# A change to a kernel

A Trainium2 kernel in Tile for eight cores. Each change is traced through the code before it is run; then its result is given, and at the end why.

## The inputs

From the reference program:

~~~python
D_MODEL = 1024
BATCH = 1
SEQ = 2048
DEPTH = 1
DEC_BATCH = 1
DEC_SEQ = 1024
PAST_LEN = 128
CONV_WIDTH = 512
CONV_KERNEL = 31
N_HEADS = 4
HEAD_DIM = 64
V_DIM = 2 * HEAD_DIM
ATTN_WIDTH = N_HEADS * V_DIM
QK_WIDTH = N_HEADS * 2 * HEAD_DIM
ROPE_THETA = 10000.0
Q_BLOCK = 128
ALPHA = (2.0 * DEPTH) ** 0.25
BETA = (8.0 * DEPTH) ** -0.25
LN_EPS = 1e-5
SPLIT_SIZES = (CONV_WIDTH, CONV_WIDTH, CONV_WIDTH,
               QK_WIDTH, QK_WIDTH, ATTN_WIDTH,
               ATTN_WIDTH,
               D_MODEL, D_MODEL)
IN_WIDTH = sum(SPLIT_SIZES)
SPLIT_POINTS = tuple(int(v) for v in np.cumsum(SPLIT_SIZES)[:-1])
kernel_name = "hybrid_conformer_diffattn_encoder"
_first_inputs = setup_float32
_narrow_inputs = setup_float32
~~~

The reference program's inputs, by name, type and shape, before any split over the cores:

~~~text
x_prompt: bfloat16 [1, 2048, 1024]
x_sample: bfloat16 [1, 1024, 1024]
w_in: bfloat16 [1, 1024, 5632]
b_in: bfloat16 [1, 5632]
conv_dw: bfloat16 [1, 31, 512]
conv_dw_b: bfloat16 [1, 512]
conv_ln_g: bfloat16 [1, 512]
conv_ln_b: bfloat16 [1, 512]
w_conv_proj: bfloat16 [1, 512, 1024]
b_conv_proj: bfloat16 [1, 1024]
lam_q1: bfloat16 [1, 64]
lam_k1: bfloat16 [1, 64]
lam_q2: bfloat16 [1, 64]
lam_k2: bfloat16 [1, 64]
subln_g: bfloat16 [1, 128]
w_attn_o: bfloat16 [1, 512, 1024]
w_out: bfloat16 [1, 1024, 1024]
b_out: bfloat16 [1, 1024]
ln_g: bfloat16 [1, 1024]
ln_b: bfloat16 [1, 1024]
~~~

## The kernel

This version passes the check below. Parts that the changes do not touch are left out, as marked.

~~~python
import math
import ml_dtypes
import numpy as np
import concourse.bass as bass
from concourse import mybir
from concourse.libnrt import PhysicalAddress, get_dma_mask_from_physical
from concourse.libnrt_rust import logical_to_physical_core_id
BF = mybir.dt.bfloat16
F32 = mybir.dt.float32
I32 = mybir.dt.int32
AF = mybir.ActivationFunctionType
ALU = mybir.AluOpType
X = mybir.AxisListType.X
NC = 8
SEQ, DSEQ, D = 2048, 1024, 1024
SP, SS = SEQ // NC, DSEQ // NC
T = SP + SS
HALO = 15
TH = T + 4 * HALO
TAPS = 31
CW = SP + 2 * HALO + SS + 2 * HALO
CN = CW - 2 * HALO
ALPHA = 2.0 ** 0.25
LAM_INIT = 0.2
EPS = 1e-5
OSC = 2.0 ** -20
OCLAMP = 3.0e19 * OSC
SSQ_MAX = 3.4028234663852886e38 * OSC * OSC
GROUPS = [list(range(8))]
C_GA, C_GB, C_CG, C_Q, C_K, C_V, C_AG, C_MC, C_MA = 0, 512, 1024, 1536, 2048, 2560, 3072, 3584, 4608
B_DWB, B_LNG, B_LNB, B_CP, B_SUB = 44, 48, 52, 56, 64
KS = 4 * SS
V1 = 4 * 129
VS = V1 + 4
ARMS = 512
SAFE = 64.0 * 60.0 * 60.0
def input_shard_spec():
    return {}
def _tables():
    bf = ml_dtypes.bfloat16
    inv = 1.0 / np.power(10000.0, np.arange(0, 64, 2, dtype=np.float32) / 64.0)
    inv128 = np.tile(inv, 4)
    tab = np.zeros((NC, 128, 2 * T + 64), dtype=np.float32)
    for r in range(NC):
        pos = np.concatenate([r * SP + np.arange(SP), r * SS + np.arange(SS)]).astype(np.float32)
        ang = inv128[:, None] * pos[None, :]
        tab[r, :, 0:T] = np.cos(ang)
        tab[r, :, T:2 * T] = np.sin(ang)
# ... lines 49 to 67 left out
def kernel(tc, ins, outs):
# ... lines 69 to 72 left out
    pid = nc.sync.partition_id()
    w_in = ins["w_in"][0]
    import contextlib
    with contextlib.ExitStack() as st:
        st.enter_context(tc.manual_schedule())
        def sbp(name, bufs=1):
            return st.enter_context(tc.sbuf_pool(name=name, bufs=bufs))
        cp = sbp("cp")
        wp = sbp("wp", 4)
        ep = sbp("ep", 4)
        tp = sbp("tp", 2)
# ... lines 84 to 88 left out
        def gt(dt=F32, n=512):
            k = mode[1][mode[0] % len(mode[1])]
            mode[0] += 1
            if k == "o":
                return pso.tile([128, n], dt, name="o")
            if k == "s":
                w = pss.tile([128, 2 * n], dt, name="s")
                return w[:, 0:n]
            return pg.tile([128, n], dt, name="g")
        xp, xs = ins["x_prompt"][0], ins["x_sample"][0]
        cst = cp.tile([128, 4, 128], BF, name="cst")
        nc.scalar.dma_start(out=cst[:], in_=cst_d[:])
        ident, perm, bones, omean = cst[:, 0, :], cst[:, 1, :], cst[:, 2, :], cst[:, 3, :]
        def wload(c0, q=None, parts=1):
            t = wp.tile([128, 8, 512], BF, name="w")
            src = w_in[:, c0:c0 + 512].rearrange("(a p) f -> p a f", p=128)
            n = 512 // parts
            for i in range(parts):
                (q or nc.sync).dma_start(out=t[:, :, i * n:(i + 1) * n], in_=src[:, :, i * n:(i + 1) * n])
            return t
        w_gb = wp.tile([128, 8, 512], BF, name="w")
        gsrc = w_in[:, C_GB:C_GB + 512].rearrange("(a p) f -> p a f", p=128)
        xn = cp.tile([128, 3, D], BF, name="xn")
        xh = ep.tile([128, D], BF, name="e")
# ... lines 113 to 122 left out
        brow = cp.tile([128, 128], BF, name="brow")
        nc.vector.memset(brow[:], 0.0)
        def rowload(r0, ap, n):
            nc.gpsimd.dma_start(out=brow[r0:r0 + n, :], in_=ap.rearrange("(n p) -> n p", p=128))
# ... lines 127 to 132 left out
        cdw = cp.tile([TAPS, 512], BF, name="cdw")
        nc.gpsimd.dma_start(out=cdw[:], in_=ins["conv_dw"][0])
        w_ga = wload(C_GA)
        tab = cp.tile([128, 2 * T + 64], BF, name="tab")
# ... lines 137 to 140 left out
        bcst = cp.tile([128, 512 + 3 * D], BF, name="bcst")
        nc.sync.dma_start(out=bcst[:, 0:512], in_=ins["b_in"][0, C_V:C_V + 512].partition_broadcast(128))
        lamv = cp.tile([128, 4, 64], BF, name="lamv")
        for i, n in enumerate(("lam_q1", "lam_k1", "lam_q2", "lam_k2")):
            nc.sync.dma_start(out=lamv[:, i, :], in_=ins[n][0].partition_broadcast(128))
        xT = cp.tile([128, 8, TH], BF, name="xT")
# ... lines 147 to 155 left out
        bT = cp.tile([128, 128], F32, name="bT")
# ... lines 157 to 159 left out
        bTh = cp.tile([128, 128], F32, name="bTh")
        nc.vector.tensor_scalar(bTh[:], in0=bT[:], scalar1=0.5, scalar2=None, op0=ALU.mult)
        cw = cp.tile([128, 4, 32], F32, name="cw")
# ... lines 163 to 166 left out
        agsc = cp.tile([128, 1], F32, name="agsc")
        nc.vector.tensor_scalar(agsc[:], in0=bT[:, B_SUB:B_SUB + 1], scalar1=0.5 * (1.0 - LAM_INIT), scalar2=None, op0=ALU.mult)
        agb = cp.tile([128, 4], F32, name="agb")
        nc.vector.tensor_scalar(agb[:], in0=bT[:, C_AG // 128:C_AG // 128 + 4], scalar1=agsc[:], scalar2=None, op0=ALU.mult)
        cgb = cp.tile([128, 4], F32, name="cgb")
        nc.vector.tensor_scalar(cgb[:], in0=bT[:, C_CG // 128:C_CG // 128 + 4], scalar1=0.25, scalar2=None, op0=ALU.mult)
        mhalf = cp.tile([128, 1], F32, name="mhalf")
        nc.gpsimd.memset(mhalf[:], -0.5)
        def lam_setup():
            lp = sp_.tile([128, 2, 64], F32, name="lp", bufs=1)
            nc.vector.tensor_tensor(lp[:, 0, :], lamv[:, 0, :], lamv[:, 1, :], op=ALU.mult)
            nc.vector.tensor_tensor(lp[:, 1, :], lamv[:, 2, :], lamv[:, 3, :], op=ALU.mult)
            ls = sp_.tile([128, 2], F32, name="ls")
            nc.vector.tensor_reduce(ls[:], in_=lp[:], axis=X, op=ALU.add)
            le = sp_.tile([128, 2], F32, name="le")
            nc.scalar.activation(out=le[:], in_=ls[:], func=AF.Exp)
            nlam = cp.tile([128, 2], F32, name="nlam")
# ... lines 184 to 187 left out
        def proj(wt, j, n):
            ps = gt()
            for k in range(8):
                nc.tensor.matmul(ps[:, 0:n], lhsT=wt[:, k, j * 128:(j + 1) * 128], rhs=xT[:, k, 0:n], start=k == 0, stop=k == 7)
            return ps
        def bcol(c0, j):
            return c0 // 128 + j
        u = cp.tile([128, 4, CW], BF, name="u")
        uh = cp.tile([128, 4, 60], BF, name="uh")
        def glu(a):
            ps = proj(w_gb, a, TH)
            tb = tp.tile([128, 512], F32, name="tb")
            i = bcol(C_GB, a)
            nc.scalar.activation(out=tb[:, 0:TH], in_=ps[:, 0:TH], func=AF.Tanh, scale=0.5, bias=bTh[:, i:i + 1])
            ps = proj(w_ga, a, TH)
            av = tp.tile([128, 512], F32, name="av")
            i = bcol(C_GA, a)
            nc.scalar.activation(out=av[:, 0:TH], in_=ps[:, 0:TH], func=AF.Identity, scale=0.5, bias=bTh[:, i:i + 1])
            nc.vector.scalar_tensor_tensor(u[:, a, 15:15 + SP], in0=tb[:, 0:SP], scalar=1.0, in1=av[:, 0:SP], op0=ALU.add, op1=ALU.mult)
            nc.vector.scalar_tensor_tensor(u[:, a, 301:301 + SS], in0=tb[:, SP:T], scalar=1.0, in1=av[:, SP:T], op0=ALU.add, op1=ALU.mult)
            nc.vector.scalar_tensor_tensor(uh[:, a, :], in0=tb[:, T:TH], scalar=1.0, in1=av[:, T:TH], op0=ALU.add, op1=ALU.mult)
            for j, o in enumerate((0, 15 + SP, 30 + SP, 45 + SP + SS)):
                nc.gpsimd.tensor_tensor(u[:, a, o:o + 15], uh[:, a, j * 15:j * 15 + 15], msk[:, j * 15:j * 15 + 15], op=ALU.mult)
        accs = [tp.tile([128, CN], F32, name=f"acc{a}", bufs=1) for a in range(4)]
        def taps(eng, a):
            acc = accs[a]
            for j in range(TAPS):
                if j == 0:
                    eng.tensor_scalar(acc[:], in0=u[:, a, 0:CN], scalar1=cw[:, a, 0:1], scalar2=bT[:, B_DWB + a:B_DWB + a + 1], op0=ALU.mult, op1=ALU.add)
                else:
                    eng.scalar_tensor_tensor(acc[:], in0=u[:, a, j:j + CN], scalar=cw[:, a, j:j + 1], in1=acc[:], op0=ALU.mult, op1=ALU.add)
                yield
        def taps_pool(a):
            acc = accs[a]
            prs = {}
            def prod(j):
                if j < TAPS:
                    prs[j] = tp.tile([128, CN], F32, name="pr", bufs=3)
                    nc.scalar.activation(out=prs[j][:], in_=u[:, a, j:j + CN], func=AF.Copy, scale=cw[:, a, j:j + 1])
            nc.scalar.activation(out=acc[:], in_=u[:, a, 0:CN], func=AF.Identity, scale=cw[:, a, 0:1], bias=bT[:, B_DWB + a:B_DWB + a + 1])
            prod(1)
            yield
            for j in range(1, TAPS):
                prod(j + 1)
                nc.gpsimd.tensor_tensor(acc[:], acc[:], prs.pop(j)[:], op=ALU.add)
                yield
        vq, pq = [], []
        def run(q, n):
            while n and q:
                g = q.pop(0)
                try:
                    next(g)
                    q.append(g)
                    n -= 1
                except StopIteration:
                    pass
        def vec(n):
            run(vq, n)
        def pvec(n):
            run(pq, n)
        payk = cp.tile([128, 4 * SP], BF, name="payk")
        payv = cp.tile([128, 2 * V1], BF, name="payv")
        pays = cp.tile([128, KS + VS], BF, name="pays")
        qT = cp.tile([128, 4, T], BF, name="qT")
        qst = cp.tile([128, 4], F32, name="qst")
        kP = cp.tile([128, NC, 4 * SP], BF, name="kP")
        vP = cp.tile([128, NC, 2 * V1], BF, name="vP")
        kvS = cp.tile([128, NC, KS + VS], BF, name="kvS")
        pv3 = payv[:].rearrange("p (t h e) -> p t h e", t=2, h=4)
        ps3 = pays[:, KS:KS + V1].rearrange("p (h e) -> p h e", h=4)
        nc.gpsimd.memset(pv3[:, :, :, 128:129], 1.0)
        nc.gpsimd.memset(ps3[:, :, 128:129], 1.0)
        def rope(wt, c0, h, dst, stat):
            ps = proj(wt, h, T)
            kb = tp.tile([128, CN], BF, name="kb")
            i = bcol(c0, h)
            nc.scalar.activation(out=kb[:, 0:T], in_=ps[:, 0:T], func=AF.Identity, bias=bT[:, i:i + 1])
            t1 = tp.tile([128, CN], BF, name="t1")
            nc.vector.tensor_tensor(t1[:, 0:T], kb[:, 0:T], cosT, op=ALU.mult)
            yield
            ps2 = gt()
            nc.tensor.matmul(ps2[:, 0:T], lhsT=perm, rhs=kb[:, 0:T], start=True, stop=True)
            t2 = tp.tile([128, CN], BF, name="t2")
            nc.vector.tensor_tensor(t2[:, 0:T], ps2[:, 0:T], sinT, op=ALU.mult)
# ... lines 272 to 274 left out
            sq = tp.tile([128, CN], BF, name="sq")
# ... lines 276 to 278 left out
            ps4 = gt()
            nc.tensor.matmul(ps4[:, 0:T], lhsT=bones, rhs=sq[:, 0:T], start=True, stop=True)
            nc.vector.tensor_reduce(stat, in_=ps4[:, 0:T], axis=X, op=ALU.max)
            yield
        def vproj(t):
            ps = gt()
            for k in range(8):
                nc.tensor.matmul(ps[:], lhsT=xT[:, k, t * 128:(t + 1) * 128], rhs=w_v[:, k, :], start=k == 0, stop=k == 7)
            dst = pv3[:, t, :, 0:128] if t < 2 else ps3[:, :, 0:128]
            nc.vector.tensor_tensor(dst, ps[:].rearrange("p (h e) -> p h e", h=4), bcst[:, 0:512].rearrange("p (h e) -> p h e", h=4), op=ALU.add)
        kst = cp.tile([128, 4], F32, name="kst")
        for a in range(4):
            glu(a)
            if a == 0:
                pq.append(taps_pool(0))
            else:
                vq.append(taps(nc.vector, a))
                vec(4 if a < 3 else 1)
                pvec(3)
        w_q = wload(C_Q)
        w_cg = wload(C_CG)
        kr = []
        for h in range(4):
            kr.append(rope(w_k, C_K, h, [(payk[:, h * SP:(h + 1) * SP], 0, SP), (pays[:, h * SS:(h + 1) * SS], SP, SS)], kst[:, h:h + 1]))
            next(kr[h])
            if h >= 1:
                next(kr[h - 1])
            vec(1)
            pvec(1)
        w_ag = wload(C_AG)
        with tc.collective(replica_groups=GROUPS, shared_outs=[kP[:], vP[:], kvS[:]], sems=3) as cc:
            incs = []
            def bcast(n, o, i):
                incs.append(cc.remote_dma_broadcast_einops(o[:], i[:], remote_sem=cc.sems[n], repeat="R p f -> S p R f"))
            vproj(0)
            next(kr[3])
            vec(2)
            next(kr[0])
            next(kr[1])
            bcast(0, kP, payk)
            vproj(1)
            vec(2)
            bcast(1, vP, payv)
            next(kr[0])
            next(kr[1])
            next(kr[2])
            next(kr[3])
            vproj(2)
            vec(1)
            next(kr[2])
            next(kr[3])
            nc.vector.tensor_scalar(pays[:, KS + V1:KS + V1 + 4], in0=kst[:], scalar1=1.02, scalar2=None, op0=ALU.mult)
            bcast(2, kvS, pays)
            for n, o in enumerate((kP, vP, kvS)):
                cc.wait_inc(cc.sems[n], incs[n], acquire=[o[:]])
        wms = [wload(C_MC)]
        for i, n in enumerate(("b_out", "ln_g", "ln_b")):
            nc.sync.dma_start(out=bcst[:, 512 + i * D:512 + (i + 1) * D], in_=ins[n][0].partition_broadcast(128))
        b_out, ln_g, ln_b = (bcst[:, 512 + i * D:512 + (i + 1) * D] for i in range(3))
        qr = []
        for h in range(4):
            qr.append(rope(w_q, C_Q, h, [(qT[:, h, :], 0, T)], qst[:, h:h + 1]))
            next(qr[h])
            if h >= 1:
                next(qr[h - 1])
            vec(1)
            pvec(1)
        wms.append(wload(C_MC + 512))
        nlam = lam_setup()
        cg = cp.tile([128, 4, T], BF, name="cg")
        ag = cp.tile([128, 4, T], BF, name="ag")
        def gate(wt, c0, j, dst, hscale, hbias):
            ps = proj(wt, j, T)
            t = tp.tile([128, 512], F32, name="tb")
            i = bcol(c0, j)
            nc.scalar.activation(out=t[:, 0:T], in_=ps[:, 0:T], func=AF.Tanh, scale=0.5, bias=bTh[:, i:i + 1])
            hh = tp.tile([128, 512], F32, name="av")
            nc.scalar.activation(out=hh[:, 0:T], in_=ps[:, 0:T], func=AF.Identity, scale=hscale, bias=hbias)
            nc.vector.scalar_tensor_tensor(dst, in0=t[:, 0:T], scalar=1.0, in1=hh[:, 0:T], op0=ALU.add, op1=ALU.mult)
        sig = cp.tile([128, 16, T], BF, name="sig")
        oc = cp.tile([128, 3, 4, 128], F32, name="oc")
        ss = cp.tile([128, 3, 4], F32, name="ss")
        slow = cp.tile([128, 3, 4, 128], BF, name="slow")
        nc.gpsimd.memset(slow[:], 0.0)
        flagf = cp.tile([128, 1], F32, name="flagf")
        esc = cp.tile([128, 1], F32, name="esc")
        flagt = cp.tile([1, 1], I32, name="flagt")
        oT = cp.tile([128, 4, T], BF, name="oT")
        ones = cp.tile([1, 128], BF, name="ones")
        nc.gpsimd.memset(ones[:], 1.0)
        kP4 = kP[:].rearrange("p r (h t) -> p r h t", h=4)
        kS4 = kvS[:, :, 0:KS].rearrange("p r (h t) -> p r h t", h=4)
        vP5 = vP[:].rearrange("p r (t h e) -> p r t h e", t=2, h=4)
        vS5 = kvS[:, :, KS:KS + V1].rearrange("p r (t h e) -> p r t h e", t=1, h=4)
        kmb = sp_.tile([128, 1], BF, name="kmb")
        def flag1():
            km = sp_.tile([128, 4], F32, name="km")
            nc.vector.tensor_reduce(km[:], in_=kvS[:, :, KS + V1:KS + V1 + 4].rearrange("p r h -> p h r"), axis=X, op=ALU.max)
            nc.vector.tensor_tensor(km[:], km[:], qst[:], op=ALU.mult)
            km1 = sp_.tile([128, 1], F32, name="km1")
            nc.vector.tensor_reduce(km1[:], in_=km[:], axis=X, op=ALU.max)
            nc.vector.tensor_scalar(kmb[:], in0=km1[:], scalar1=1.02, scalar2=None, op0=ALU.mult)
        def flag2():
            psf = gt(BF, 1024)
            nc.tensor.transpose(psf[0:1, 0:128], kmb[:], ident)
            kmx = sp_.tile([1, 1], BF, name="kmx")
            nc.vector.tensor_reduce(kmx[:], in_=psf[0:1, 0:128], axis=X, op=ALU.max)
            nc.vector.tensor_scalar(flagt[:], in0=kmx[:], scalar1=SAFE, scalar2=None, op0=ALU.is_lt)
            psb = gt()
            nc.tensor.matmul(psb[:, 0:1], lhsT=ones[:], rhs=kmx[:], start=True, stop=True)
            nc.vector.tensor_scalar(flagf[:], in0=psb[:, 0:1], scalar1=SAFE, scalar2=None, op0=ALU.is_lt)
            nc.vector.tensor_scalar(esc[:], in0=flagf[:], scalar1=0.125, scalar2=None, op0=ALU.mult)
        def geom(prompt):
            nq = SP if prompt else SS
            k4, v5 = (kP4, vP5) if prompt else (kS4, vS5)
            return nq, 0 if prompt else SP, k4, v5, nq // 128, 512 // nq
        def evac(o, eng):
            oe = tp.tile([128, 258], F32, name="oe")
            (nc.scalar.copy if eng else nc.vector.tensor_copy)(oe[:], o[:, 0:258])
            return oe
        def normalize(oe, t, h):
            o2 = oe[:].rearrange("p (c e) -> p c e", c=2)
            r = sp_.tile([128, 2], F32, name="r")
            nc.vector.reciprocal(r[:].rearrange("p (c o) -> p c o", o=1), o2[:, :, 128:129])
            nc.vector.tensor_tensor(r[:], r[:], nlam[:], op=ALU.mult)
            tmp = sp_.tile([128, 128], F32, name="otmp", bufs=2)
            nc.vector.tensor_scalar(tmp[:], in0=o2[:, 1, 0:128], scalar1=r[:, 1:2], scalar2=None, op0=ALU.mult)
            nc.vector.scalar_tensor_tensor(oc[:, t, h, :], in0=o2[:, 0, 0:128], scalar=r[:, 0:1], in1=tmp[:], op0=ALU.mult, op1=ALU.add)
            nc.vector.tensor_scalar(oc[:, t, h, :], in0=oc[:, t, h, :], scalar1=OCLAMP, scalar2=-OCLAMP, op0=ALU.min, op1=ALU.max)
        def fin_sq(t0, t1, h):
            for t in range(t0, t1):
                sq = sp_.tile([128, 128], F32, name="osq", bufs=2)
                nc.scalar.activation(out=sq[:], in_=oc[:, t, h, :], func=AF.Square, accum_out=ss[:, t, h:h + 1])
        fins = {}
        def fin_stat(t0, t1, h):
            n = t1 - t0
            fin = sp_.tile([128, 2], F32, name="fin")
            rr = sp_.tile([128, 2], F32, name="rr")
            nc.vector.tensor_scalar(fin[:, 0:n], in0=ss[:, t0:t1, h], scalar1=SSQ_MAX, scalar2=None, op0=ALU.is_le)
            nc.vector.tensor_scalar(rr[:, 0:n], in0=ss[:, t0:t1, h], scalar1=1.0 / 128.0, scalar2=EPS * OSC * OSC, op0=ALU.mult, op1=ALU.add)
            nc.gpsimd.tensor_tensor(rr[:, 0:n], rr[:, 0:n], mhalf[:].to_broadcast([128, n]), op=ALU.pow)
            fins[0] = (fin, rr)
        def fin_on(t0, t1, h, fast=True):
            fin, rr = fins[0]
            n = t1 - t0
            if fast:
                nc.vector.scalar_tensor_tensor(rr[:, 0:n], in0=rr[:, 0:n], scalar=flagf[:], in1=fin[:, 0:n], op0=ALU.mult, op1=ALU.mult)
                on = tp.tile([128, 2, 128], BF, name="on")
            else:
                nc.vector.tensor_tensor(rr[:, 0:n], rr[:, 0:n], fin[:, 0:n], op=ALU.mult)
                on = slow[:, t0:t1, h, :]
            for t in range(t0, t1):
                nc.scalar.activation(out=on[:, t - t0, :], in_=oc[:, t, h, :], func=AF.Copy, scale=rr[:, t - t0:t - t0 + 1])
            fins[1] = on
        def fin_tr(t0, t1, h):
            on = fins[1]
            ps = gt()
            for t in range(t0, t1):
                o = ps[:, (t - t0) * 128:(t - t0 + 1) * 128]
                nc.tensor.matmul(o, lhsT=on[:, t - t0, :], rhs=ident, start=True, stop=False)
                nc.tensor.matmul(o, lhsT=slow[:, t, h, :], rhs=ident, start=False, stop=True)
            c = slice(t0 * 128, t1 * 128)
            nc.vector.tensor_tensor(oT[:, h, c], ps[:, 0:(t1 - t0) * 128], ag[:, h, c], op=ALU.mult)
        def fallback():
            flag = nc.values_load(flagt[0:1, 0:1], min_val=0, max_val=1)
            with tc.If(flag == 0):
                for prompt in (False, True):
                    nq, q0, k4, v5, nqt, per = geom(prompt)
                    nr = 4 // nqt
                    ng = NC // nr
                    t0 = 0 if prompt else 2
                    for h in range(4):
                        for qt in range(nqt):
                            o = pso.tile([128, 512], F32, name="o")
                            for c in range(2):
                                ch = slice(c * 64, c * 64 + 64)
                                lq = qT[ch, h, q0 + qt * 128:q0 + (qt + 1) * 128]
                                mx = sp_.tile([128, 4], F32, name="mx")
                                def scores(g):
                                    s = pg.tile([128, 512], F32, name="g")
                                    nc.tensor.matmul(s[:].rearrange("p (r t) -> p r t", r=nr), lhsT=lq, rhs=k4[ch, g * nr:(g + 1) * nr, h, :], start=True, stop=True)
                                    return s
                                for g in range(ng):
                                    s = scores(g)
                                    nc.vector.tensor_reduce(mx[:, g:g + 1], in_=s[:], axis=X, op=ALU.max)
                                nm = sp_.tile([128, 1], F32, name="nm")
                                nc.vector.tensor_reduce(nm[:], in_=mx[:, 0:ng], axis=X, op=ALU.max)
                                nc.vector.tensor_scalar(nm[:], in0=nm[:], scalar1=-0.125, scalar2=None, op0=ALU.mult)
                                for g in range(ng):
                                    s = scores(g)
                                    e = ep.tile([128, 2, 512], BF, name="e")
                                    nc.scalar.activation(out=e[:, 0, :], in_=s[:], func=AF.Exp, scale=0.125, bias=nm[:])
                                    pt = pg.tile([128, 1024], BF, name="g")
                                    for b in range(4):
                                        nc.tensor.transpose(pt[:, b * 128:(b + 1) * 128], e[:, 0, b * 128:(b + 1) * 128], ident)
                                    nc.vector.tensor_copy(e[:, 1, :], pt[:, 0:512])
                                    for b in range(4):
                                        r, tt = g * nr + b // nqt, b % nqt
                                        nc.tensor.matmul(o[:, c * 129:(c + 1) * 129], lhsT=e[:, 1, b * 128:(b + 1) * 128], rhs=v5[:, r, tt, h, :], start=c == 0 and g == 0 and b == 0, stop=c == 1 and g == ng - 1 and b == 3, skip_group_check=True)
                            normalize(evac(o, 0), t0 + qt, h)
                        fin_sq(t0, t0 + nqt, h)
                        fin_stat(t0, t0 + nqt, h)
                        fin_on(t0, t0 + nqt, h, fast=False)
        def xn_items():
            nc.gpsimd.tensor_scalar(b_out, in0=b_out, scalar1=1.0 / ALPHA, scalar2=None, op0=ALU.mult)
            yield
            for t in range(3):
                nc.gpsimd.tensor_tensor(xn[:, t, :], xn[:, t, :], b_out, op=ALU.add)
                yield
        pq.append(xn_items())
        for j in range(4):
# ... lines 490 to 495 left out
            elif j == 2:
                next(qr[0])
                next(qr[2])
            else:
                next(qr[1])
                next(qr[3])
            vec(2)
            pvec(1)
        wms.append(wload(C_MA))
        for j in range(4):
            gate(w_ag, C_AG, j, ag[:, j, :], agsc[:], agb[:, j:j + 1])
            if j == 0:
                next(qr[2])
            elif j == 1:
                next(qr[3])
            elif j == 2:
                flag1()
            else:
                flag2()
            vec(2)
            pvec(1)
        wms.append(wload(C_MA + 512))
        fallback()
        mode[1] = "g"
        mps = [None]
        def mgate_half(i):
            g = i // 2
            if i % 2 == 0:
                mps[0] = gt()
            ps = mps[0]
            for k in range(4 * (i % 2), 4 * (i % 2) + 4):
                nc.tensor.matmul(ps[:, 0:T], lhsT=wms[g // 4][:, k, (g % 4) * 128:(g % 4 + 1) * 128], rhs=xT[:, k, 0:T], start=k == 0, stop=k == 7)
            if i % 2 == 1:
                t = tp.tile([128, 512], F32, name="tb")
                c = bcol(C_MC, g)
                nc.scalar.activation(out=t[:, 0:T], in_=ps[:, 0:T], func=AF.Tanh, scale=0.5, bias=bTh[:, c:c + 1])
                nc.gpsimd.tensor_scalar(sig[:, g, :], in0=t[:, 0:T], scalar1=0.5, scalar2=0.5, op0=ALU.mult, op1=ALU.add)
        uf = u[:, :, 0:T]
        ln = {}
        def ln_copy():
            ln["cb"] = []
            for a in range(4):
                cb = tp.tile([128, CN], BF, name="t2" if a % 2 else "sq")
                nc.gpsimd.tensor_copy(cb[:], accs[a][:])
                ln["cb"].append(cb)
        def ln_mean():
            psm = gt()
            for a in range(4):
                nc.tensor.matmul(psm[:, 0:CN], lhsT=omean, rhs=ln["cb"][a][:], start=a == 0, stop=a == 3)
            mean = tp.tile([128, CN], F32, name="mean", bufs=1)
            nc.vector.tensor_copy(mean[:], psm[:, 0:CN])
            for a in range(4):
                nc.vector.tensor_tensor(accs[a][:], accs[a][:], mean[:], op=ALU.subtract)
        def ln_sq():
            ln["sq"] = []
            for a in range(4):
                sq = tp.tile([128, CN], BF, name="kb" if a % 2 else "t1")
                if a % 2:
                    nc.scalar.activation(out=sq[:], in_=accs[a][:], func=AF.Square)
                else:
                    nc.gpsimd.tensor_tensor(sq[:], accs[a][:], accs[a][:], op=ALU.mult)
                ln["sq"].append(sq)
        def ln_var():
            psv = gt()
            for s, o in enumerate((0, 128, SP + 30)):
                for a in range(4):
                    nc.tensor.matmul(psv[:, s:s + 1], lhsT=ln["sq"][a][:, o:o + 128], rhs=omean[:, 0:1], start=a == 0, stop=a == 3)
            rv = sp_.tile([128, 3], F32, name="rv")
            nc.vector.tensor_scalar(rv[:], in0=psv[:, 0:3], scalar1=EPS, scalar2=None, op0=ALU.add)
            nc.gpsimd.tensor_tensor(rv[:], rv[:], mhalf[:].to_broadcast([128, 3]), op=ALU.pow)
            ln["rv"] = rv
        def ln_diag():
            rv = ln["rv"]
            nc.vector.tensor_scalar(rv[:], in0=rv[:], scalar1=512.0, scalar2=None, op0=ALU.mult)
            ln["dr"] = []
            for s in range(3):
                dr = tp.tile([128, 128], BF, name="dr", bufs=3)
                nc.vector.tensor_scalar(dr[:], in0=ident, scalar1=rv[:, s:s + 1], scalar2=None, op0=ALU.mult)
                ln["dr"].append(dr)
        def ln_rstd():
            psr = gt()
            for s in range(3):
                nc.tensor.matmul(psr[:, s * 128:(s + 1) * 128], lhsT=omean, rhs=ln["dr"][s][:], start=True, stop=True)
            rst = tp.tile([128, T], BF, name="rst", bufs=1)
            nc.vector.tensor_copy(rst[:], psr[:, 0:T])
            ln["rst"] = rst
        def ln_hat(a):
            rst = ln["rst"]
            gcol, bc = bT[:, B_LNG + a:B_LNG + a + 1], bT[:, B_LNB + a:B_LNB + a + 1]
            xhat = tp.tile([128, T], BF, name="xhat")
            nc.vector.tensor_tensor(xhat[:, 0:SP], accs[a][:, 0:SP], rst[:, 0:SP], op=ALU.mult)
            nc.vector.tensor_tensor(xhat[:, SP:T], accs[a][:, SP + 30:CN], rst[:, SP:T], op=ALU.mult)
            hl = tp.tile([128, T], BF, name="hl", bufs=4)
            nc.vector.tensor_scalar(hl[:], in0=xhat[:], scalar1=gcol, scalar2=bc, op0=ALU.mult, op1=ALU.add)
            ln["hl", a] = hl
        def ln_tanh(a):
            hl = ln["hl", a]
            t = tp.tile([128, 512], F32, name="av")
            nc.scalar.activation(out=t[:, 0:T], in_=hl[:], func=AF.Tanh, scale=0.5)
            nc.vector.scalar_tensor_tensor(hl[:], in0=t[:, 0:T], scalar=1.0, in1=hl[:], op0=ALU.add, op1=ALU.mult)
            nc.vector.tensor_tensor(uf[:, a, :], hl[:], cg[:, a, :], op=ALU.mult)
        mc = sig[:, 0:8, :]
        wl = {}
        def load_cp():
            wl["cp"] = wp.tile([128, 4, D], BF, name="w")
            nc.sync.dma_start(out=wl["cp"][:], in_=ins["w_conv_proj"][0].rearrange("(a p) f -> p a f", p=128))
        def load_ao():
            wl["ao"] = wp.tile([128, 4, D], BF, name="w")
            nc.sync.dma_start(out=wl["ao"][:], in_=ins["w_attn_o"][0].rearrange("(a p) f -> p a f", p=128))
        def load_o(hf):
            wl[hf] = wp.tile([128, 8, 512], BF, name="w")
            nc.sync.dma_start(out=wl[hf][:], in_=ins["w_out"][0][:, hf * 512:(hf + 1) * 512].rearrange("(a p) f -> p a f", p=128))
        def yconv(d):
            ps = gt()
            for k in range(4):
                nc.tensor.matmul(ps[:, 0:T], lhsT=wl["cp"][:, k, d * 128:(d + 1) * 128], rhs=uf[:, k, :], start=k == 0, stop=k == 3)
            nc.vector.scalar_tensor_tensor(mc[:, d, :], in0=ps[:, 0:T], scalar=bT[:, B_CP + d:B_CP + d + 1], in1=sig[:, d, :], op0=ALU.add, op1=ALU.mult)
        mg = cp.tile([128, 8, T], BF, name="mg")
        def yattn(d, c0, n):
            c = slice(c0, c0 + n)
            ps = gt()
            for k in range(4):
                nc.tensor.matmul(ps[:, 0:n], lhsT=wl["ao"][:, k, d * 128:(d + 1) * 128], rhs=oT[:, k, c], start=k == 0, stop=k == 3)
            ya = tp.tile([128, T], BF, name="ya")
            nc.vector.tensor_tensor(ya[:, 0:n], ps[:, 0:n], sig[:, 8 + d, c], op=ALU.mult)
            nc.vector.tensor_tensor(mg[:, d, c], ya[:, 0:n], mc[:, d, c], op=ALU.add)
        epst = cp.tile([128, 1], F32, name="epst")
        nc.gpsimd.memset(epst[:], EPS)
        def out_tile(t):
            z = [tp.tile([128, 512], F32, name=n) for n in ("tb", "av")]
            bs = sp_.tile([128, 2, 6], F32, name="bs")
            for hf in range(2):
                ps = gt()
                for k in range(8):
                    nc.tensor.matmul(ps[:], lhsT=mg[:, k, t * 128:(t + 1) * 128], rhs=wl[hf][:, k, :], start=k == 0, stop=k == 7)
                nc.vector.scalar_tensor_tensor(z[hf][:], in0=xn[:, t, hf * 512:(hf + 1) * 512], scalar=ALPHA, in1=ps[:], op0=ALU.mult, op1=ALU.add)
                nc.vector.bn_stats(out=bs[:, hf, :], in_=z[hf][:])
            mv = sp_.tile([128, 2], F32, name="mv")
            nc.vector.bn_aggr(out=mv[:], in_=bs[:])
            rs = sp_.tile([128, 2], F32, name="rs")
            nc.scalar.activation(out=rs[:, 0:1], in_=mv[:, 1:2], func=AF.Sqrt, bias=epst[:])
            nc.vector.reciprocal(rs[:, 0:1], rs[:, 0:1])
            nc.vector.tensor_scalar(rs[:, 1:2], in0=mv[:, 0:1], scalar1=rs[:, 0:1], scalar2=-1.0, op0=ALU.mult, op1=ALU.mult)
            ob = ep.tile([128, D], BF, name="e")
            for hf in range(2):
                s = slice(hf * 512, (hf + 1) * 512)
                nc.scalar.activation(out=ob[:, s], in_=z[hf][:], func=AF.Identity, scale=rs[:, 0:1], bias=rs[:, 1:2])
                nc.vector.tensor_tensor(ob[:, s], ob[:, s], ln_g[:, s], op=ALU.mult)
                nc.vector.tensor_tensor(ob[:, s], ob[:, s], ln_b[:, s], op=ALU.add)
            return ob
        def gather(obs):
            gas = [x[:, :, 0:D] for x in (kP, vP, kvS)]
            with tc.collective(replica_groups=GROUPS, shared_outs=gas, sems=3) as cc:
                for arm in tc.SwitchCoreId([mybir.EngineType.Pool], n=ARMS):
                    rank = arm.logical % NC
                    chip = [logical_to_physical_core_id(arm.logical - rank + r, arm.node_id_4) for r in range(NC)]
                    to = PhysicalAddress.from_phys(chip[0], node_id=arm.node_id_4)
                    masks = [get_dma_mask_from_physical(p, chip[0]) for p in chip]
                    for i, (t, ob) in enumerate(obs):
                        cc.remote_dma(gas[i][:, rank, :], ob[:], remote_sem=cc.sems[i], pid=to.pnc, routing_id=to.rid, dma_engine_mask=masks[rank])
                    if rank == 0:
                        for i in range(len(obs)):
                            cc.wait_inc(cc.sems[i], sum(m.bit_count() for m in masks), acquire=[gas[i]])
            for i, (t, ob) in enumerate(obs):
                if t < 2:
                    dst = outs[0][0].rearrange("(r i p) f -> i p r f", r=NC, i=2)[t]
                else:
                    dst = outs[1][0].rearrange("(r p) f -> p r f", r=NC)
                nc.sync.dma_start(out=dst, in_=gas[i])
        later = {}
        def at(n, f, *a):
            later.setdefault(n, []).append((f, a))
        seq = [(False, h, g, 2) for h in range(4) for g in range(2)] + [(True, h, g, 8) for h in range(4) for g in range(8)]
        halves = [n for n, (p, h, g, ng) in enumerate(seq) if not p or g < 6]
        at(9, load_cp)
        at(19, load_ao)
        at(30, load_o, 0)
        at(39, load_o, 1)
        L0 = 26
        at(L0, vec, 200)
        at(L0, ln_copy)
        at(L0 + 2, ln_mean)
        at(L0 + 4, ln_sq)
        at(L0 + 6, ln_var)
        at(L0 + 7, ln_diag)
        at(L0 + 8, ln_rstd)
        for a in range(4):
            at(L0 + 9 + a, ln_hat, a)
            at(L0 + 10 + a, ln_tanh, a)
        def qk(n):
            prompt, h, g, ng = seq[n]
            nq, q0, k4, v5, nqt, per = geom(prompt)
            s = pss.tile([128, 2, per, nq], F32, name="s")
            for i in range(per):
                r, tt = divmod(g * per + i, nqt)
                for c in range(2):
                    nc.tensor.matmul(s[:, c, i, :], lhsT=k4[c * 64:c * 64 + 64, r, h, tt * 128:(tt + 1) * 128], rhs=qT[c * 64:c * 64 + 64, h, q0:q0 + nq], start=True, stop=True)
            e = ep.tile([128, 2, per, nq], BF, name="e")
            nc.scalar.activation(out=e[:], in_=s[:], func=AF.Exp, scale=esc[:])
            return e
        os = {}
        def pv(n, e, now):
            prompt, h, g, ng = seq[n]
            nq, q0, k4, v5, nqt, per = geom(prompt)
            if g == 0:
                os[0] = [pso.tile([128, 512], F32, name="o") for _ in range(nqt)]
            for i in range(per):
                r, tt = divmod(g * per + i, nqt)
                for qt in range(nqt):
                    for c in range(2):
                        nc.tensor.matmul(os[0][qt][:, c * 129:(c + 1) * 129], lhsT=e[:, c, i, qt * 128:(qt + 1) * 128], rhs=v5[:, r, tt, h, :], start=g == 0 and i == 0 and c == 0, stop=g == ng - 1 and i == per - 1 and c == 1, skip_group_check=True)
            if g == ng - 1:
                t0 = 0 if prompt else 2
                oes = [evac(os[0][qt], qt) for qt in range(nqt)]
                for qt in range(nqt):
                    normalize(oes[qt], t0 + qt, h)
                for i, f in enumerate((fin_sq, fin_stat, fin_on, fin_tr)):
                    at(now + 1 + i + i // 3, f, t0, t0 + nqt, h)
        def events(n):
            for f, a in later.pop(n, []):
                f(*a)
        prev = None
        for n in range(len(seq)):
# ... lines 719 to 725 left out
            vec(2)
            pvec(1)
        n = len(seq)
        pv(n - 1, prev, n)
        mode[1] = "gs"
# ... lines 731 to 735 left out
        mode[1] = "gosgos"
        for d in range(8):
            yattn(d, SP, SS)
        obs = [(2, out_tile(2))]
        for d in range(8):
            yattn(d, 0, SP)
        for t in range(2):
            obs.append((t, out_tile(t)))
        gather(obs)
~~~

## The check

Each version is built for the chip and then run in the instruction-level simulator with its race detector on. The run must end, and the outputs must be finite and agree with the reference within bounds. A version can fail by a data race, a semaphore race, a deadlock, NaN or inf, wrong values, a read of memory that it has not written, or a refusal by the build. The simulator fills memory that was never written with NaN and refuses most reads of bytes that still belong to an earlier tile. Tile gives a tile its slot at its first write; tiles of one tag take their slots in the order in which the code first writes them, while other ready work may be reordered; a deadlock over slots is found when the kernel is built.

## Change 1, to the kernel above

~~~diff
--- before.py
+++ after.py
@@ -1,4 +1,4 @@
-import math
+import itertools
 import ml_dtypes
 import numpy as np
 import concourse.bass as bass
@@ -31,7 +31,8 @@
 B_DWB, B_LNG, B_LNB, B_CP, B_SUB = 44, 48, 52, 56, 64
 KS = 4 * SS
 V1 = 4 * 129
-VS = V1 + 4
+VP = 2 * V1 + 4
+PTAPS = 8
 ARMS = 512
 SAFE = 64.0 * 60.0 * 60.0
 def input_shard_spec():
@@ -199,6 +200,7 @@
             tb = tp.tile([128, 512], F32, name="tb")
             i = bcol(C_GB, a)
             nc.scalar.activation(out=tb[:, 0:TH], in_=ps[:, 0:TH], func=AF.Tanh, scale=0.5, bias=bTh[:, i:i + 1])
+            pvec(1)
             ps = proj(w_ga, a, TH)
             av = tp.tile([128, 512], F32, name="av")
             i = bcol(C_GA, a)
@@ -209,25 +211,33 @@
             for j, o in enumerate((0, 15 + SP, 30 + SP, 45 + SP + SS)):
                 nc.gpsimd.tensor_tensor(u[:, a, o:o + 15], uh[:, a, j * 15:j * 15 + 15], msk[:, j * 15:j * 15 + 15], op=ALU.mult)
         accs = [tp.tile([128, CN], F32, name=f"acc{a}", bufs=1) for a in range(4)]
-        def taps(eng, a):
+        def taps(eng, a, n=TAPS):
             acc = accs[a]
-            for j in range(TAPS):
+            for j in range(n):
                 if j == 0:
                     eng.tensor_scalar(acc[:], in0=u[:, a, 0:CN], scalar1=cw[:, a, 0:1], scalar2=bT[:, B_DWB + a:B_DWB + a + 1], op0=ALU.mult, op1=ALU.add)
                 else:
                     eng.scalar_tensor_tensor(acc[:], in0=u[:, a, j:j + CN], scalar=cw[:, a, j:j + 1], in1=acc[:], op0=ALU.mult, op1=ALU.add)
                 yield
-        def taps_pool(a):
-            acc = accs[a]
+        accb = tp.tile([128, CN], F32, name="accb", bufs=1)
+        act_ok = [True]
+        def taps_pool(a, acc, j0, j1, bias):
             prs = {}
             def prod(j):
-                if j < TAPS:
-                    prs[j] = tp.tile([128, CN], F32, name="pr", bufs=3)
-                    nc.scalar.activation(out=prs[j][:], in_=u[:, a, j:j + CN], func=AF.Copy, scale=cw[:, a, j:j + 1])
-            nc.scalar.activation(out=acc[:], in_=u[:, a, 0:CN], func=AF.Identity, scale=cw[:, a, 0:1], bias=bT[:, B_DWB + a:B_DWB + a + 1])
-            prod(1)
+                if j < j1:
+                    prs[j] = tp.tile([128, CN], F32, name="pr")
+                    src = u[:, a, j:j + CN]
+                    if act_ok[0]:
+                        nc.scalar.activation(out=prs[j][:], in_=src, func=AF.Copy, scale=cw[:, a, j:j + 1])
+                    else:
+                        nc.gpsimd.tensor_scalar(prs[j][:], in0=src, scalar1=cw[:, a, j:j + 1], scalar2=None, op0=ALU.mult)
+            if bias:
+                nc.gpsimd.tensor_scalar(acc[:], in0=u[:, a, j0:j0 + CN], scalar1=cw[:, a, j0:j0 + 1], scalar2=bT[:, B_DWB + a:B_DWB + a + 1], op0=ALU.mult, op1=ALU.add)
+            else:
+                nc.gpsimd.tensor_scalar(acc[:], in0=u[:, a, j0:j0 + CN], scalar1=cw[:, a, j0:j0 + 1], scalar2=None, op0=ALU.mult)
+            prod(j0 + 1)
             yield
-            for j in range(1, TAPS):
+            for j in range(j0 + 1, j1):
                 prod(j + 1)
                 nc.gpsimd.tensor_tensor(acc[:], acc[:], prs.pop(j)[:], op=ALU.add)
                 yield
@@ -246,14 +256,14 @@
         def pvec(n):
             run(pq, n)
         payk = cp.tile([128, 4 * SP], BF, name="payk")
-        payv = cp.tile([128, 2 * V1], BF, name="payv")
-        pays = cp.tile([128, KS + VS], BF, name="pays")
+        payv = cp.tile([128, VP], BF, name="payv")
+        pays = cp.tile([128, KS + V1], BF, name="pays")
         qT = cp.tile([128, 4, T], BF, name="qT")
         qst = cp.tile([128, 4], F32, name="qst")
         kP = cp.tile([128, NC, 4 * SP], BF, name="kP")
-        vP = cp.tile([128, NC, 2 * V1], BF, name="vP")
-        kvS = cp.tile([128, NC, KS + VS], BF, name="kvS")
-        pv3 = payv[:].rearrange("p (t h e) -> p t h e", t=2, h=4)
+        vP = cp.tile([128, NC, VP], BF, name="vP")
+        kvS = cp.tile([128, NC, KS + V1], BF, name="kvS")
+        pv3 = payv[:, 0:2 * V1].rearrange("p (t h e) -> p t h e", t=2, h=4)
         ps3 = pays[:, KS:KS + V1].rearrange("p (h e) -> p h e", h=4)
         nc.gpsimd.memset(pv3[:, :, :, 128:129], 1.0)
         nc.gpsimd.memset(ps3[:, :, 128:129], 1.0)
@@ -290,11 +300,11 @@
         for a in range(4):
             glu(a)
             if a == 0:
-                pq.append(taps_pool(0))
+                pq.append(itertools.chain(taps_pool(0, accs[0], 0, TAPS, True), taps_pool(1, accb, TAPS - PTAPS, TAPS, False)))
             else:
-                vq.append(taps(nc.vector, a))
+                vq.append(taps(nc.vector, a, TAPS - PTAPS if a == 1 else TAPS))
                 vec(4 if a < 3 else 1)
-                pvec(3)
+                pvec(1)
         w_q = wload(C_Q)
         w_cg = wload(C_CG)
         kr = []
@@ -317,23 +327,23 @@
             next(kr[1])
             bcast(0, kP, payk)
             vproj(1)
-            vec(2)
-            bcast(1, vP, payv)
+            vec(1)
             next(kr[0])
             next(kr[1])
             next(kr[2])
             next(kr[3])
             vproj(2)
-            vec(1)
             next(kr[2])
             next(kr[3])
-            nc.vector.tensor_scalar(pays[:, KS + V1:KS + V1 + 4], in0=kst[:], scalar1=1.02, scalar2=None, op0=ALU.mult)
+            nc.vector.tensor_scalar(payv[:, 2 * V1:VP], in0=kst[:], scalar1=1.02, scalar2=None, op0=ALU.mult)
+            vec(2)
+            bcast(1, vP, payv)
             bcast(2, kvS, pays)
             for n, o in enumerate((kP, vP, kvS)):
                 cc.wait_inc(cc.sems[n], incs[n], acquire=[o[:]])
-        wms = [wload(C_MC)]
+        wms = [wload(C_MC, nc.gpsimd)]
         for i, n in enumerate(("b_out", "ln_g", "ln_b")):
-            nc.sync.dma_start(out=bcst[:, 512 + i * D:512 + (i + 1) * D], in_=ins[n][0].partition_broadcast(128))
+            nc.gpsimd.dma_start(out=bcst[:, 512 + i * D:512 + (i + 1) * D], in_=ins[n][0].partition_broadcast(128))
         b_out, ln_g, ln_b = (bcst[:, 512 + i * D:512 + (i + 1) * D] for i in range(3))
         qr = []
         for h in range(4):
@@ -361,19 +371,19 @@
         slow = cp.tile([128, 3, 4, 128], BF, name="slow")
         nc.gpsimd.memset(slow[:], 0.0)
         flagf = cp.tile([128, 1], F32, name="flagf")
-        esc = cp.tile([128, 1], F32, name="esc")
+        flk = []
         flagt = cp.tile([1, 1], I32, name="flagt")
         oT = cp.tile([128, 4, T], BF, name="oT")
         ones = cp.tile([1, 128], BF, name="ones")
         nc.gpsimd.memset(ones[:], 1.0)
         kP4 = kP[:].rearrange("p r (h t) -> p r h t", h=4)
         kS4 = kvS[:, :, 0:KS].rearrange("p r (h t) -> p r h t", h=4)
-        vP5 = vP[:].rearrange("p r (t h e) -> p r t h e", t=2, h=4)
+        vP5 = vP[:, :, 0:2 * V1].rearrange("p r (t h e) -> p r t h e", t=2, h=4)
         vS5 = kvS[:, :, KS:KS + V1].rearrange("p r (t h e) -> p r t h e", t=1, h=4)
         kmb = sp_.tile([128, 1], BF, name="kmb")
         def flag1():
             km = sp_.tile([128, 4], F32, name="km")
-            nc.vector.tensor_reduce(km[:], in_=kvS[:, :, KS + V1:KS + V1 + 4].rearrange("p r h -> p h r"), axis=X, op=ALU.max)
+            nc.vector.tensor_reduce(km[:], in_=vP[:, :, 2 * V1:VP].rearrange("p r h -> p h r"), axis=X, op=ALU.max)
             nc.vector.tensor_tensor(km[:], km[:], qst[:], op=ALU.mult)
             km1 = sp_.tile([128, 1], F32, name="km1")
             nc.vector.tensor_reduce(km1[:], in_=km[:], axis=X, op=ALU.max)
@@ -384,10 +394,11 @@
             kmx = sp_.tile([1, 1], BF, name="kmx")
             nc.vector.tensor_reduce(kmx[:], in_=psf[0:1, 0:128], axis=X, op=ALU.max)
             nc.vector.tensor_scalar(flagt[:], in0=kmx[:], scalar1=SAFE, scalar2=None, op0=ALU.is_lt)
+            flk.append(kmx)
+        def flag3():
             psb = gt()
-            nc.tensor.matmul(psb[:, 0:1], lhsT=ones[:], rhs=kmx[:], start=True, stop=True)
+            nc.tensor.matmul(psb[:, 0:1], lhsT=ones[:], rhs=flk[0][:], start=True, stop=True)
             nc.vector.tensor_scalar(flagf[:], in0=psb[:, 0:1], scalar1=SAFE, scalar2=None, op0=ALU.is_lt)
-            nc.vector.tensor_scalar(esc[:], in0=flagf[:], scalar1=0.125, scalar2=None, op0=ALU.mult)
         def geom(prompt):
             nq = SP if prompt else SS
             k4, v5 = (kP4, vP5) if prompt else (kS4, vS5)
@@ -428,7 +439,7 @@
                 nc.vector.tensor_tensor(rr[:, 0:n], rr[:, 0:n], fin[:, 0:n], op=ALU.mult)
                 on = slow[:, t0:t1, h, :]
             for t in range(t0, t1):
-                nc.scalar.activation(out=on[:, t - t0, :], in_=oc[:, t, h, :], func=AF.Copy, scale=rr[:, t - t0:t - t0 + 1])
+                nc.gpsimd.tensor_scalar(on[:, t - t0, :], in0=oc[:, t, h, :], scalar1=rr[:, t - t0:t - t0 + 1], scalar2=None, op0=ALU.mult)
             fins[1] = on
         def fin_tr(t0, t1, h):
             on = fins[1]
@@ -508,14 +519,17 @@
                 next(qr[2])
             elif j == 1:
                 next(qr[3])
+                flag1()
             elif j == 2:
-                flag1()
+                flag2()
             else:
-                flag2()
-            vec(2)
+                flag3()
+            vec(2 if j != 3 else 0)
             pvec(1)
         wms.append(wload(C_MA + 512))
+        act_ok[0] = False
         fallback()
+        nc.vector.tensor_scalar(qT[:], in0=qT[:], scalar1=flagf[:], scalar2=None, op0=ALU.mult)
         mode[1] = "g"
         mps = [None]
         def mgate_half(i):
@@ -544,11 +558,12 @@
                 nc.tensor.matmul(psm[:, 0:CN], lhsT=omean, rhs=ln["cb"][a][:], start=a == 0, stop=a == 3)
             mean = tp.tile([128, CN], F32, name="mean", bufs=1)
             nc.vector.tensor_copy(mean[:], psm[:, 0:CN])
-            for a in range(4):
-                nc.vector.tensor_tensor(accs[a][:], accs[a][:], mean[:], op=ALU.subtract)
-        def ln_sq():
+            ln["mean"] = mean
             ln["sq"] = []
-            for a in range(4):
+        def ln_sub(a):
+            nc.vector.tensor_tensor(accs[a][:], accs[a][:], ln["mean"][:], op=ALU.subtract)
+        def ln_sq(a):
+            if True:
                 sq = tp.tile([128, CN], BF, name="kb" if a % 2 else "t1")
                 if a % 2:
                     nc.scalar.activation(out=sq[:], in_=accs[a][:], func=AF.Square)
@@ -616,9 +631,9 @@
             ps = gt()
             for k in range(4):
                 nc.tensor.matmul(ps[:, 0:n], lhsT=wl["ao"][:, k, d * 128:(d + 1) * 128], rhs=oT[:, k, c], start=k == 0, stop=k == 3)
-            ya = tp.tile([128, T], BF, name="ya")
+            ya = tp.tile([128, SP], BF, name="ya")
             nc.vector.tensor_tensor(ya[:, 0:n], ps[:, 0:n], sig[:, 8 + d, c], op=ALU.mult)
-            nc.vector.tensor_tensor(mg[:, d, c], ya[:, 0:n], mc[:, d, c], op=ALU.add)
+            nc.gpsimd.tensor_tensor(mg[:, d, c], ya[:, 0:n], mc[:, d, c], op=ALU.add)
         epst = cp.tile([128, 1], F32, name="epst")
         nc.gpsimd.memset(epst[:], EPS)
         def out_tile(t):
@@ -643,25 +658,24 @@
                 nc.vector.tensor_tensor(ob[:, s], ob[:, s], ln_g[:, s], op=ALU.mult)
                 nc.vector.tensor_tensor(ob[:, s], ob[:, s], ln_b[:, s], op=ALU.add)
             return ob
-        def gather(obs):
-            gas = [x[:, :, 0:D] for x in (kP, vP, kvS)]
-            with tc.collective(replica_groups=GROUPS, shared_outs=gas, sems=3) as cc:
-                for arm in tc.SwitchCoreId([mybir.EngineType.Pool], n=ARMS):
-                    rank = arm.logical % NC
-                    chip = [logical_to_physical_core_id(arm.logical - rank + r, arm.node_id_4) for r in range(NC)]
-                    to = PhysicalAddress.from_phys(chip[0], node_id=arm.node_id_4)
-                    masks = [get_dma_mask_from_physical(p, chip[0]) for p in chip]
-                    for i, (t, ob) in enumerate(obs):
-                        cc.remote_dma(gas[i][:, rank, :], ob[:], remote_sem=cc.sems[i], pid=to.pnc, routing_id=to.rid, dma_engine_mask=masks[rank])
-                    if rank == 0:
-                        for i in range(len(obs)):
-                            cc.wait_inc(cc.sems[i], sum(m.bit_count() for m in masks), acquire=[gas[i]])
-            for i, (t, ob) in enumerate(obs):
+        gas = [x[:, :, 0:D] for x in (kP, vP, kvS)]
+        def send(cc, obs):
+            for arm in tc.SwitchCoreId([mybir.EngineType.Pool], n=ARMS):
+                rank = arm.logical % NC
+                chip = [logical_to_physical_core_id(arm.logical - rank + r, arm.node_id_4) for r in range(NC)]
+                to = PhysicalAddress.from_phys(chip[0], node_id=arm.node_id_4)
+                masks = [get_dma_mask_from_physical(p, chip[0]) for p in chip]
+                for t, ob in obs:
+                    cc.remote_dma(gas[t][:, rank, :], ob[:], remote_sem=cc.sems[t], pid=to.pnc, routing_id=to.rid, dma_engine_mask=masks[rank])
+                if rank == 0:
+                    for t, ob in obs:
+                        cc.wait_inc(cc.sems[t], sum(m.bit_count() for m in masks), acquire=[gas[t]])
+            for t, ob in obs:
                 if t < 2:
                     dst = outs[0][0].rearrange("(r i p) f -> i p r f", r=NC, i=2)[t]
                 else:
                     dst = outs[1][0].rearrange("(r p) f -> p r f", r=NC)
-                nc.sync.dma_start(out=dst, in_=gas[i])
+                nc.sync.dma_start(out=dst, in_=gas[t])
         later = {}
         def at(n, f, *a):
             later.setdefault(n, []).append((f, a))
@@ -671,17 +685,23 @@
         at(19, load_ao)
         at(30, load_o, 0)
         at(39, load_o, 1)
-        L0 = 26
-        at(L0, vec, 200)
-        at(L0, ln_copy)
+        L0 = 24
+        def conv_end():
+            vec(200)
+            pvec(200)
+            nc.vector.tensor_tensor(accs[1][:], accs[1][:], accb[:], op=ALU.add)
+        at(L0 - 1, conv_end)
+        at(L0 + 0, ln_copy)
         at(L0 + 2, ln_mean)
-        at(L0 + 4, ln_sq)
+        for a in range(4):
+            at(L0 + 2 + a // 2, ln_sub, a)
+            at(L0 + 3 + a // 2, ln_sq, a)
         at(L0 + 6, ln_var)
         at(L0 + 7, ln_diag)
-        at(L0 + 8, ln_rstd)
+        at(L0 + 9, ln_rstd)
         for a in range(4):
-            at(L0 + 9 + a, ln_hat, a)
-            at(L0 + 10 + a, ln_tanh, a)
+            at(L0 + 10 + a, ln_hat, a)
+            at(L0 + 11 + a, ln_tanh, a)
         def qk(n):
             prompt, h, g, ng = seq[n]
             nq, q0, k4, v5, nqt, per = geom(prompt)
@@ -691,7 +711,7 @@
                 for c in range(2):
                     nc.tensor.matmul(s[:, c, i, :], lhsT=k4[c * 64:c * 64 + 64, r, h, tt * 128:(tt + 1) * 128], rhs=qT[c * 64:c * 64 + 64, h, q0:q0 + nq], start=True, stop=True)
             e = ep.tile([128, 2, per, nq], BF, name="e")
-            nc.scalar.activation(out=e[:], in_=s[:], func=AF.Exp, scale=esc[:])
+            nc.scalar.activation(out=e[:], in_=s[:], func=AF.Exp, scale=0.125)
             return e
         os = {}
         def pv(n, e, now):
@@ -736,9 +756,9 @@
         mode[1] = "gosgos"
         for d in range(8):
             yattn(d, SP, SS)
-        obs = [(2, out_tile(2))]
-        for d in range(8):
-            yattn(d, 0, SP)
-        for t in range(2):
-            obs.append((t, out_tile(t)))
-        gather(obs)
+        ob = out_tile(2)
+        with tc.collective(replica_groups=GROUPS, shared_outs=gas, sems=3) as cc:
+            send(cc, [(2, ob)])
+            for d in range(8):
+                yattn(d, 0, SP)
+            send(cc, [(t, out_tile(t)) for t in range(2)])
~~~

### Trace

1. The diff in order.
- `math` becomes `itertools`; `VS` goes; `VP` = 1036 and `PTAPS` = 8 arrive.
- `glu` gains a `pvec(1)`.
- `taps` takes a count. `taps_pool` takes an accumulator, a range and a bias flag; `pr` drops from 3 slots to 2; `accb` is new.
- The K maxima move from `pays`/`kvS` to the tail of `payv`/`vP`; `bcast(1)` moves later.
- C_MC and the `bcst` rows load from `nc.gpsimd`.
- `esc` goes; `flag2` splits into `flag2`/`flag3`; `qT` is multiplied by `flagf` after `fallback()`.
- `fin_on` scales on Pool.
- The LN events are split and moved; `conv_end` is new.
- `ya` narrows; the `mg` add goes to Pool.
- `gather` becomes `send`, called twice in one collective and indexed by t.

2. Names. The printed uses of `VS` (`pays`, `kvS`) and `esc` (`flag2`, `qk`) are all rewritten, and no printed line uses `math.`. The left-out parts (partly `_tables`, `lam_setup`, `rope`) are not guessed at.

3. Conv split. `taps(nc.vector, 1, 23)` covers taps 0..22 with the bias. `taps_pool(1, accb, 23, 31, False)` starts `accb` from tap 23, then adds 24..30. The union is 31 taps, and the bias enters once. CW = 256+30+128+30 = 444 and CN = 414, so j = 30 ends at column 444, in bounds.

4. Does the second chained generator run before `u[:, 1]` exists? `chain` enters it only after 31 yields of `taps_pool(0)`. In `glu(1)`..`glu(3)` and the pvecs after them only 6 steps are taken, so `u[:, 1]` is written long before in the code, and Tile orders the read after it.

5. Two `pr` slots. First trip: `prod(1)` takes slot 0. At j = 1, `prod(2)` takes slot 1, then the add reads pr1. At j = 2, `prod(3)` needs slot 0, whose reader, the add of j = 1, is already earlier on Pool. At j = 30, `prod(31)` does nothing. Across the chain, accb's `prod(24)` needs a slot whose add has already been issued. Once `act_ok[0]` is False, Pool writes the product itself, after the preceding add in its own program. No circular wait. Tile supplies the waits, including those between Pool instructions.

6. Is `accb` complete when read? `conv_end` runs `vec(200)` and `pvec(200)` before the add into `accs[1]`. At most 31 + 8 + 4 steps remain in `pq`. `ln_copy` is at event 24, `conv_end` at 23. Closed.

7. Space. `accb` adds 1656 bytes, the lost third `pr` slot returns 1656. `payv` +8, `pays` −8, `vP` +64, `kvS` −64; `ya` and `esc` shrink. No growth.

8. Payloads. `payv[:, 0:2 * V1]` is 1032 columns = 2·4·129, so the rearrangement holds. Columns 1032..1035 are written from `kst` after the final `next(kr[2])` and `next(kr[3])`, and `bcast(1, vP, payv)` follows. `vproj(0)`, `vproj(1)` and the memset fill the rest. `pays` has 1028 columns: K parts from `rope`, V from `vproj(2)` and the ones memset. `flag1` reads `vP[:, :, 2 * V1:VP]`, after `wait_inc` with `acquire=[o[:]]`.

9. Pool loads. Could C_MC on the Pool queue wait for a slot for ever? Its `w` slot comes from an earlier weight tile, and the `w_k` and `w_v` uses all precede it: the K projections and `vproj(2)` are PE work emitted before. That PE work needs nothing from a later Pool instruction. Plain SWDGE loads without transpose are legal there, and `bcst[:, 512:]` has no earlier reader.

10. Flags. `next(qr[3])` in ag j = 1 precedes `flag1()`; the old code also made no later qr call, so `qst` is final. `flag2` leaves `kmx` in `flk`; `flag3` reads `flk[0]`. The PSUM calls stay in number: psf after gate 2, psb after gate 3. `fallback()` loads `flagt`, which is written in `flag2`. Its slow path reads unscaled `qT` before the in-place multiply. With flagf = 1 the multiply changes nothing and `scale=0.125` equals the old `esc`; with flagf = 0 finite scores become 0, Exp gives 1, and `fin_on` still multiplies by `flagf`.

11. Pool operands: `oc`, `rr`, `on`, `slow`, `ya`, `mc`, `mg`, `u`, `cw` and `bT` are all SBUF tiles; none is PSUM, which the Trainium skill forbids to Pool. Both pointer scalars in the biased start are F32.

12. LN order. Event 26: `ln_mean`, sub 0, sub 1. Event 27: sq 0, sq 1, sub 2, sub 3. Event 28: sq 2, sq 3. `ln["sq"]` is created in `ln_mean` and filled in a order, two tiles each of `t1` and `kb`. Var is at 30, diag 31, rstd 33, hat 34..37, tanh 35..38, each after its source. The last tanh was at 39, so later consumers are not overtaken.

13. Question: can the moved `gt()` calls starve an open `mps[0]`? `halves` opens a g tile at an even n and closes it at n+1. Mean falls at 26 (even), var at 30 (g = 6, no half there), rstd at 33 (odd). `fin_tr` falls at now+5 = 21, 29, 37, 45 for the prompt heads, taking now as group end + 1; the loop body that would show it is left out. Whichever side of the half the events run, no interval holds two extra g tiles: 26 has only mean, 29 only fin_tr, 33 only rstd. The tile count of `pg` is left out, but one extra open tile already occurs with the old event 28 or the old fin_tr.

14. The final collective. All `qk` and `pv` reads of `kP`, `vP`, `kvS` precede it. `gas` is 1024 wide, within 1024, 1036 and 1028. First `send`: `ob` of t = 2 goes to `gas[2]` with `cc.sems[2]`. Second: t = 0, 1 with sems 0 and 1. Each semaphore gets one round of eight senders and one wait for the sum of mask bits, so no increment can meet another's wait.

15. Does rank 0's first wait stall the group? Its Pool blocks in the arm until all eight t = 2 tiles land, and only then runs the Pool `mg` adds. Peers' first sends depend on their own `out_tile(2)` and on this core having entered the collective, not on its later Pool work. No cycle. The output DMA reads `gas[t]` after `acquire=[gas[t]]` of the same tensor; it now sits inside the context, while remaining remote writes go to `kP` and `vP`, other tensors. Other ranks read their own settled copies. `ob` uses `ep` with 4 slots and only two more are taken, so no source is overwritten.

16. `ya` of 256 columns holds n = 128 and n = 256. `mg` is written by Pool and read by PE in `out_tile`, ordered by Tile.

17. No fault is established. The riskiest new access is the output DMA of `gas[2]` inside the still open collective; `cc.wait_inc(cc.sems[t], ..., acquire=[gas[t]])` closes it. What remains is builder behaviour with two switches in one collective. The forecast is a pass.

Verdict before the run: it passes the check (chance of passing: 77 in 100).

### Result

The version passed the check.

## Why change 1 passed

A near version deadlocked:

~~~text
concourse.bass_interp.DeadlockException: Deadlock detected!
Tile pr_2623 (needed by I-2624, InstTensorScalarPtr from kernel.py::233) is waiting for a slot of tag 'pr' (without tag= or offset=, a tile's tag is its name) of pool 'tp' (bufs=2); all of that tag's slots are held by pr_2553, pr_2586.
Tile tb_2798 (needed by I-2799, InstActivation from kernel.py::546) is waiting for a slot of tag 'tb' (without tag= or offset=, a tile's tag is its name) of pool 'tp' (bufs=2); all of that tag's slots are held by tb_2641, tb_2718.
[cut]
~~~

From that version to this one:

~~~diff
--- before.py
+++ after.py
@@ -1,3 +1,3 @@
-import math
+import itertools
 import ml_dtypes
 import numpy as np
@@ -301,5 +301,5 @@
             glu(a)
             if a == 0:
-                pq.append(taps_pool(0, accs[0], 0, TAPS, True))
+                pq.append(itertools.chain(taps_pool(0, accs[0], 0, TAPS, True), taps_pool(1, accb, TAPS - PTAPS, TAPS, False)))
             else:
                 vq.append(taps(nc.vector, a, TAPS - PTAPS if a == 1 else TAPS))
@@ -532,5 +532,4 @@
         nc.vector.tensor_scalar(qT[:], in0=qT[:], scalar1=flagf[:], scalar2=None, op0=ALU.mult)
         mode[1] = "g"
-        pq.append(taps_pool(1, accb, TAPS - PTAPS, TAPS, False))
         mps = [None]
         def mgate_half(i):
~~~

The likeliest place to break is the `pr` tag. Its line lost `bufs=3`, so it has the two slots shown in the message. `taps_pool` writes `prod(j + 1)` before the add that reads `prs.pop(j)`. At each yield one generator therefore holds one slot, and its next step briefly uses both.

`itertools.chain(...)` keeps a single tap generator in `pq`. The one for `accb` starts after the 31 yields of `taps_pool(0, ...)`. `prod(31)` allocates nothing, so the last add leaves no product waiting.

The near version appended `taps_pool(1, accb, ...)` separately after `fallback()`. The printed `pvec` calls take the first generator to only 18 yields by then, and `run` alternates the queue. Likely `pr_2553` and `pr_2586` are one held product of each generator, and `pr_2623` is the next product. That product now comes from `nc.gpsimd.tensor_scalar`, which stands on Pool ahead of the add that would free a slot.

The rule comes from the message and the code: a tile whose slots are all held waits until one of the holders has had its last use. The Trainium skill's PSUM page adds that GpSimd's queue is strict FIFO. The `tb` line is likely a consequence, since `mgate_half` reads `tb` on the stuck Pool. The build found this, so no program reaches a chip.

The trace in hindsight. The forecast was right. Steps 4 and 5 decided it: the chain delays the `accb` generator, and each product finds a slot whose add is already issued. They do not say that two live generators would need a third slot, and step 17 names the `gas[2]` output DMA as the riskiest access instead.

Step 15 is false: "Its Pool blocks in the arm until all eight t = 2 tiles land". By default `cc.wait_inc` executes nothing; this core's later accesses to the buffers in `acquire=` wait. The `mg` adds are not held by it.

The pass settles, for the simulator, the two-switch doubt of step 17. Step 13 rests on the left-out loop body and the left-out size of `pg`.

To carry over. When, under `tc.manual_schedule()`, generators in a round-robin queue share a tag, each keeps a tile across its yield, and the next tile's writer stands on one engine ahead of the reader that frees a slot, add one held slot per live generator to the slot the next step takes, and compare with `bufs`. Chaining them removes the extra holder only if the first ends with none held.
